# A change to a kernel

A Trainium2 kernel in raw Bass. Each change is traced through the code before it is run; then its result is given, and at the end why.

## The inputs

From the reference program:

~~~python
D_MODEL = 2048
BATCH = 1
SEQ = 512
DEPTH = 2
D_MIX = D_MODEL
BR = D_MIX // 4
CONV_A_WIDTH = 3
ATT_HEADS = 8
ATT_HEAD_DIM = BR // ATT_HEADS
DILATIONS = ((128, 1), (512, 4), (2048, 16))
BLK = 128
REL_BUCKETS = 32
REL_MAX_DIST = 2048
LRU_HEADS = 8
LRU_HEAD_DIM = BR // LRU_HEADS
CONV_C_WIDTH = 4
LRU_C = 8.0
S5_CH = 16
S5_GROUPS = BR // S5_CH
S5_STATE = 64
N_IN = 4 * BR + 4 * BR + 2 * BR + 2 * BR
ALPHA = (2 * DEPTH) ** 0.25
BETA = (8 * DEPTH) ** -0.25
LN_EPS = 1e-5
kernel_name = "hybrid_parallel_conv_dilattn_rglru_s5"
~~~

The reference program's inputs, by name, type and shape:

~~~text
x: float32 [1, 512, 2048]
c: float32 [1, 2048]
rel_bias: float32 [32, 8]
w_ada: float32 [2, 2048, 6144]
b_ada: float32 [2, 6144]
w_in: float32 [2, 2048, 6144]
conv_a: float32 [2, 3, 512]
conv_c: float32 [2, 4, 512]
conv_c_b: float32 [2, 512]
lru_wa: float32 [2, 8, 64, 64]
lru_ba: float32 [2, 512]
lru_wx: float32 [2, 8, 64, 64]
lru_bx: float32 [2, 512]
lru_lambda: float32 [2, 512]
s5_lam_re: float32 [2, 32, 64]
s5_lam_im: float32 [2, 32, 64]
s5_log_dt: float32 [2, 32]
s5_b_re: float32 [2, 32, 64, 16]
s5_b_im: float32 [2, 32, 64, 16]
s5_c_re: float32 [2, 32, 16, 64]
s5_c_im: float32 [2, 32, 16, 64]
s5_d: float32 [2, 512]
s5_w_glu: float32 [2, 512, 512]
s5_b_glu: float32 [2, 512]
w_out: float32 [2, 2048, 2048]
ln_g: float32 [2, 2048]
ln_b: float32 [2, 2048]
~~~

## The kernel

This version passes the check below. Parts that the changes do not touch are left out, as marked.

~~~python
import math
from contextlib import ExitStack
import numpy as np
import concourse.bass as bass
from concourse import mybir
F32 = mybir.dt.float32
F32R = mybir.dt.float32r
I32 = mybir.dt.int32
ALU = mybir.AluOpType
ACT = mybir.ActivationFunctionType
AX_X = mybir.AxisListType.X
P = 128
D = 2048
S = 512
DEPTH = 2
BR = D // 4
KT = D // P
CT = BR // P
ST = S // P
# ... lines 20 to 33 left out
UNITS = ("d_u", "c_x", "q", "k", "v", "c_g", "d_g", "a_c", "a_x", "b_g", "a_g", "a_b")
COLUMN = dict(a_b=0, a_c=1, a_x=2, a_g=3, q=4, k=5, v=6, b_g=7, c_x=8, c_g=9, d_u=10, d_g=11)
HALF = 2 * len(UNITS)
KH = KT // 2
NRAW, NHL = 3, 2
# ... lines 39 to 48 left out
EARLY = 4
EARLY_BANK = (5, 6, 0, 1)
EARLY_N = 2 * EARLY
DVE_LO = EARLY + 2
PRO_AT = [[(1, 3, 6), (1, 3, 5, 7), (1, 3, 5, 7), (1, 2, 4, 5, 7)], [()] * EARLY]
EARLY_TURN = ((3, 7, 4), (3, 7, 4))
# ... lines 55 to 72 left out
def half_unit(n, first=False):
# ... lines 74 to 76 left out
def unit_end(u, first=False):
    return EARLY + u if first and u < EARLY else 2 * u + 1
DRIVE = (((2, 0), (3, 0)), ((4, 1), (7, 0)), ((2, 1), (3, 1)), ((4, 2), (7, 2)))
class Signal:
    def __init__(self, sem, per=0, first=0):
        self.sem, self.per, self.first, self.local = sem, per, first, 0
    def at(self, n, step=0):
        return step * self.per + (self.first + n)
class Line:
    def __init__(self, eng):
        self.eng, self.step, self.last = eng, 0, None
# ... lines 88 to 95 left out
        self.step = step
        for s in sigs:
            s.local = 0
def trunk(nc, A, out):
    x_norm = nc.dram_tensor("x_norm_scratch", (S, D), F32, kind="Internal").ap()
    gate_rows_d = nc.dram_tensor("gate_rows_scratch", (DEPTH, D), F32, kind="Internal").ap()
    bias_rows_d = nc.dram_tensor("bias_rows_scratch", (HEADS, REPLICAS, 640), F32, kind="Internal").ap()
    with ExitStack() as ctx:
        def sb(name, shape, dt=F32):
            return ctx.enter_context(nc.sbuf_tensor(name, shape, dt))
        def signal(name, per=0, first=0):
            return Signal(ctx.enter_context(nc.semaphore(name)), per, first)
# ... lines 108 to 111 left out
        op_hi = [op[:, k, :] for k in range(KT)]
# ... lines 113 to 115 left out
        raw = sb("raw", [P, NRAW, KH * P])
        w_hi = sb("w_hi", [P, NHL, KH * P], F32R)
        w_lo = sb("w_lo", [P, NHL, KH * P], F32R)
# ... lines 119 to 189 left out
        rows = [late[:, 2 * l, P * l:P * l + 2 * P].rearrange("p (a b) -> p a b", a=2) for l in range(DEPTH)]
# ... lines 191 to 193 left out
        tmp = late[:, 3, 0:2 * P].rearrange("p (a l b) -> p a l b", a=8, l=DEPTH)
# ... lines 195 to 214 left out
        x_io = signal("x_io")
# ... lines 216 to 225 left out
        layers = []
        in_both = {}
        def both_layers(name, each):
            if name not in in_both:
                in_both[name] = signal(name)
            return Signal(in_both[name].sem, 0, each * len(layers))
        for l in range(DEPTH):
            s, n = Layer(), f"_{l}"
            s.raw_in = [signal(f"raw_in{i}" + n, HALF // NRAW * 16) for i in range(NRAW)]
# ... lines 235 to 241 stand in the diff
            free = [6, 6, 2, 2, 4, 6, 5, 4]
            s.full = [signal(f"full{b}" + n, full[b]) if full[b] else None for b in range(8)]
            s.free = [signal(f"free{b}" + n, free[b], 1) for b in range(8)]
            s.s5_in = signal("s5_in" + n, 64)
            s.mix_in = signal("mix_in" + n, 96)
            s.scale_sum = signal("scale_sum" + n) if l < DEPTH - 1 else None
            s.scale_kept = signal("scale_kept" + n) if l < DEPTH - 1 else None
# ... lines 249 to 271 left out
            s.op_hi = signal("op_hi_done" + n)
# ... lines 273 to 280 left out
            s.ln_in = signal("ln_in" + n) if l == DEPTH - 1 else None
# ... lines 282 to 286 left out
            s.xn = signal("xn" + n)
            layers.append(s)
# ... lines 289 to 292 left out
        xn_v = x_norm.rearrange("(s p) n -> p s n", p=P)
# ... lines 294 to 302 left out
        def _(sp):
# ... lines 304 to 306 left out
            def raw_load(l, step, n):
                s, (u, half) = layers[l], half_unit(n, l == 0 and step == 0)
                at = step * P + COLUMN[UNITS[u]] * BR
                sp.wait_ge(s.raw_used.sem, s.raw_used.at(n + 1 - NRAW, step))
                sp.dma_start(raw[:, n % NRAW, :].rearrange("p (k n) -> p k n", k=KH),
                             w_in_v[l, :, half * KH:(half + 1) * KH, at:at + P])\
                    .then_inc(s.raw_in[n % NRAW].sem, 16)
# ... lines 314 to 325 left out
            def x_load(half):
                w = slice(half * D // 2, (half + 1) * D // 2)
                sp.dma_start(z[:, :, w], x_v[:, :, w]).then_inc(x_io.sem, 16)
            for a in range(PRO_TILES):
                half, k = a // KT, a % KT
# ... lines 331 to 344 left out
            for l, s in enumerate(layers):
# ... lines 346 to 354 left out
                def bias_loads(step):
                    if step:
                        sp.wait_ge(s.to_act.sem, s.to_act.at(2, step - 1))
                    elif l:
                        sp.wait_ge(layers[l - 1].mm_done.sem, layers[l - 1].mm_done.at(W_OUT, CT))
# ... lines 360 to 372 left out
                if l == 0:
                    raw_load(0, 0, DVE_LO - 1)
# ... lines 375 to 383 left out
                for step in range(CT):
                    first = l == 0 and step == 0
                    for n in range(DVE_LO if first else 0, HALF):
                        if step or n >= NRAW:
                            raw_load(l, step, n)
                        if l and step == 0 and n == NRAW - 1:
# ... lines 390 to 395 stand in the diff
                            if n == 18:
                                bias_loads(step + 1)
                            if n == 22:
                                s5_loads(l, step + 1)
                        for place, at_half in enumerate(FIRST_ADA_AT if first else ADA_AT):
                            if (at_half if first else max(at_half, 2 - step)) == n:
                                ada_loads(step, place)
                def scale_pair(pair):
                    for a in (2 * pair, 2 * pair + 1):
                        at = 16 * P + S * (a // KT)
                        ada_load(a, CT, w_ada_v[l + 1, a % KT, :, at:at + S])
                for n in range(W_OUT):
                    chunk, kk = n // 8, OUT_K[n % 8]
                    sp.wait_ge(s.raw_used.sem, s.raw_used.at(n + 1 - NRAW, CT))
                    sp.dma_start(raw[:, n % NRAW, :].rearrange("p (k n) -> p k n", k=2),
                                 w_out_v[l, :, 2 * kk:2 * kk + 2, chunk * S:(chunk + 1) * S])\
                        .then_inc(s.raw_in[n % NRAW].sem, 16)
                    for pair in range(CT * KT // 2 if l < DEPTH - 1 else 0):
                        if n == (pair if pair < 2 else PAIRS_AT[pair - 2] + NRAW):
                            scale_pair(pair)
                    if n == NRAW - 1:
                        sp.wait_ge(s.step_end.sem, s.step_end.at(0, CT))
# ... lines 418 to 427 left out
                    if n == 10:
                        sp.wait_ge(s.op_hi.sem, 2 * KT)
                        sp.wait_ge(s.op_lo.sem, 2 * KT)
                        if l:
                            sp.wait_ge(x_io.sem, 16 * (2 + ST))
                        for t in range(ST):
                            sp.dma_start(z[:, t, :], (xn_v if l else x_v)[:, t, :]).then_inc(s.z_in.sem, 16)
                    for i, name in ((0, "ln_g"), (1, "ln_b")):
# ... lines 436 to 438 left out
                                .then_inc(s.z_in.sem, 16)
                        if l == DEPTH - 1 and n == 10 + ST + i:
                            for to in (ln_last[i], *((out_v[:, 0, :], out_v[:, 1, :]) if i else ())):
                                sp.dma_start(to, A[name][l].partition_broadcast(P)).then_inc(s.ln_in.sem, 16)
                if l < DEPTH - 1:
# ... lines 444 to 451 stand in the diff
                        sp.wait_ge(s.xn.sem, len(scaled_pieces) + i + 1)
                        sp.dma_start(out_v[:, t, a:b], z[:, t, a:b]).then_inc(out_dma.sem, 16)
                    sp.wait_ge(out_dma.sem, 16 * len(whole_pieces))
                    sp.wait_ge(sum_dma.sem, 16 * len(scaled_pieces))
        @block.gpsimd
        def _(pool):
            for sig in (*layers[0].from_one, *layers[1].from_one):
                pool.sem_inc(sig.sem, 1)
# ... lines 460 to 498 left out
            for l, s in enumerate(layers):
                pool.sem_inc(s.raw_used.sem, NRAW)
                def split_lo(n, step, ahead=0):
                    pool.wait_ge(s.neg_done.sem, s.neg_done.at(n + 1, step) + ahead * HALF)
                    pool.dma_start(w_lo[:, n % NHL, :], raw[:, n % NRAW, :], accum_op=ALU.add)\
                        .then_inc(s.lo_in[n % NHL].sem, 16)
                if l == 0:
                    pool.sem_inc(s.neg_done.sem, DVE_LO)
# ... lines 507 to 514 stand in the diff
            pool.wait_ge(layers[DEPTH - 1].ln_in.sem, 16 * 4)
            for i, (t, a, b) in enumerate(scaled_pieces):
                pool.wait_ge(scaled.sem, i + 1)
                pool.dma_start(out_v[:, t, a:b], z[:, t, a:b], accum_op=ALU.add).then_inc(sum_dma.sem, 16)
        @block.scalar
        def _(act):
            act.wait_ge(setup_dve.sem, 1)
            act.activation(cond[:, :], gate1[:, :], ACT.Tanh, scale=0.5).then_inc(setup_act.sem, 1)
# ... lines 523 to 533 left out
            for l in range(DEPTH):
# ... lines 535 to 538 left out
            act.activation(tmp[:, 2, :, 0:4], tmp[:, 2, :, 0:4], ACT.Exp).then_inc(setup_act.sem, 1)
            act.activation(tmp[:, 0, :, :], tmp[:, 0, :, :], ACT.Tanh, scale=0.5).then_inc(setup_act.sem, 1)
            act.activation(tmp[:, 5, :, :], tmp[:, 1, :, :], ACT.Sin, scale=TWO_PI).then_inc(setup_act.sem, 1)
            act.activation(tmp[:, 6, :, :], tmp[:, 1, :, :], ACT.Sin, scale=TWO_PI / 2).then_inc(setup_act.sem, 1)
            act.wait_ge(setup_dve.sem, 5)
# ... lines 544 to 563 stand in the diff
                def split_hi_first(n):
                    act.wait_ge(s.raw_in[n % NRAW].sem, 16 * (n // NRAW + 1))
                    act.wait_ge(s.hi_used.sem, n + 1)
                    if n >= NHL:
                        act.wait_ge(first_lo_done.sem, n + 1 - NHL)
                    act.activation(w_hi[:, n % NHL, :], raw[:, n % NRAW, :], ACT.Copy).then_inc(s.hi_done.sem, 1)
                def channel_bank(k):
                    return bank[3 + k % 4 if l else EARLY_TURN[k // KH][k % KH % 3]][:, :]
                def modulate(k):
                    act.wait_ge(s.h_bank.sem, k + 1)
                    act.wait_ge(s.hs.sem, 2 if l else k // KH + 1)
                    scale, shift = hs[:, 0, k:k + 1], hs[:, 1, k:k + 1]
                    act.activation(op_hi[k], channel_bank(k), ACT.Identity, scale=scale, bias=shift)\
                        .then_inc(s.op_hi.sem, 1)
# ... lines 578 to 581 left out
                    act.activation(hf[:, k % 2, :], channel_bank(k), ACT.Identity, scale=scale, bias=shift)\
                        .then_inc(s.hf_done.sem, 1)
                if l == 0:
                    for n in range(NHL):
                        split_hi_first(n)
                    for k in range(KH):
                        modulate(k)
                    for n in range(NHL, DVE_LO - 1):
                        split_hi_first(n)
                    for k in range(KH, KT):
                        modulate(k)
                    split_hi_first(DVE_LO - 1)
# ... lines 594 to 600 stand in the diff
                        return bank[EARLY_BANK[u] if first and u < EARLY else u % 2][:, :], s.free[u % 2]
                    def copy(name, dst, scale=1.0):
                        ps, free = unit(name)
                        act.activation(dst, ps, ACT.Copy, scale=scale).then_inc(free.sem, 1)
                    def gate(name, i, use):
                        ps, free = unit(name)
                        act.wait_ge(s.gate_used[i].sem, s.gate_used[i].at(use, ct))
                        act.activation(gt[:, i, :], ps, ACT.Tanh, scale=0.5)
                        act.activation(gx[:, i, :], ps, ACT.Copy).then_inc(free.sem, 1)
                    def exps(h):
                        act.wait_ge(s.to_act.sem, s.to_act.at(2, ct))
                        for t in range(ST):
                            i = ST * h + t
                            e = act.activation(prob_of[h][t], prob_of[h][t], ACT.Exp, bias=soft[:, 1, i:i + 1],
                                               scale=1.0, accum_out=soft[:, 2, i:i + 1])
                        e.then_inc(s.from_act.sem, 1)
                    def p_copy(g):
# ... lines 618 to 622 left out
                        for h in range(2):
                            act.wait_ge(s.full[5 + h].sem, s.full[5 + h].at(1 + ST + g + 1, ct))
                            act.activation(p_t[h][g % 2][:, 0:n], bank[5 + h][:, 0:n], ACT.Copy).then_inc(s.p_copy.sem, 1)
                    def lru():
                        act.wait_ge(s.full[5].sem, s.full[5].at(1, ct))
                        act.wait_ge(s.full[6].sem, s.full[6].at(1, ct))
                        act.activation(lru_s[0], bank[5][:, :], ACT.Tanh, scale=0.5,
                                       bias=lru_c[:, l, bass.ds(ct + 4, 1)]).then_inc(s.free[5].sem, 1)
                        act.activation(lru_s[1], bank[6][:, :], ACT.Tanh, scale=0.5,
                                       bias=lru_c[:, l, bass.ds(ct + 8, 1)]).then_inc(s.free[6].sem, 1)
                        act.wait_ge(s.free[5].sem, s.free[5].at(1, ct))
                        act.activation(lru_s[2], lru_s[0], ACT.Exp, scale=lru_c[:, l, bass.ds(ct + 12, 1)],
                                       bias=lru_c[:, l, bass.ds(ct + 12, 1)])
                        act.activation(lru_s[0], lru_s[0], ACT.Tanh, scale=lru_c[:, l, bass.ds(ct, 1)],
# ... lines 637 to 639 left out
                    def rotation():
                        act.wait_ge(s.to_act.sem, s.to_act.at(1, ct))
                        act.activation(rot[:, 0, :, :], rot[:, 0, :, :], ACT.Sin, scale=TWO_PI)
                        act.activation(rot[:, 1, :, :], rot[:, 1, :, :], ACT.Sin, scale=-TWO_PI,
                                       bias=consts[:, 0:1]).then_inc(s.from_act.sem, 1)
                        act.wait_ge(s.full[4].sem, s.full[4].at(1, ct))
                        act.activation(s5_w[:, :, :].rearrange("p a b -> p (a b)"), bank[4][:, :], ACT.Copy)\
                            .then_inc(s.free[4].sem, 1)
                    def after(name):
                        return unit_end(UNITS.index(name), first) + 2
# ... lines 650 to 656 stand in the diff
                            act.wait_ge(s.gate_used[1].sem, s.gate_used[1].at(0, ct))
                            act.activation(u_d, ps, ACT.Copy)
                            for h in range(2):
                                swapped = act.activation(u_swap[64 * h:64 * h + 64, :], ps[64 - 64 * h:128 - 64 * h, :], ACT.Copy)
                            swapped.then_inc(free.sem, 1)
# ... lines 662 to 667 left out
                        if n == 8 and not first:
# ... lines 669 to 671 left out
                        if n == EARLY + 5 and first:
# ... lines 673 to 675 left out
                        if n == 13:
                            act.wait_ge(s.full[7].sem, s.full[7].at(2, ct))
                            act.wait_ge(s.pv_done.sem, s.pv_done.at(0, ct))
                            act.activation(work[:, 10, :], bank[7][:, :], ACT.Copy).then_inc(s.free[7].sem, 1)
# ... lines 680 to 692 left out
                            act.wait_ge(s.c_done.sem, s.c_done.at(SQ, ct))
                            gate("b_g", 0, 1)
                        if n == 23:
                            gate("a_g", 1, 1)
                    split_hi(0, ct, 1)
# ... lines 698 to 706 stand in the diff
                    act.wait_ge(slot.sem, slot.at(16 * (n // NRAW + 1), CT))
                    if slot_of(n) < NHL:
                        act.wait_ge(s.hi_used.sem, s.hi_used.at(before(n), CT))
                        act.wait_ge(s.raw_used.sem, s.raw_used.at(before(n), CT))
                    act.activation(out_hi[slot_of(n)], raw[:, n % NRAW, :], ACT.Copy).then_inc(s.hi_done.sem, 1)
                def late_op_hi(m):
                    act.wait_ge(s.d_done.sem, s.d_done.at(m + 1))
                    act.activation(op_hi[12 + m], glu_t[:, m, :], ACT.Copy).then_inc(s.op_hi.sem, 1)
                act.wait_ge(s.mm_done.sem, s.mm_done.at(0, CT))
                for k in EARLY_K:
                    if k == 8:
                        act.wait_ge(s.gate_used[0].sem, s.gate_used[0].at(1, CT - 1))
                    if k == 4:
                        act.wait_ge(s.gate_used[0].sem, s.gate_used[0].at(2, CT - 1))
                    if k == 0:
                        act.wait_ge(s.gate_used[1].sem, s.gate_used[1].at(2, CT - 1))
                    act.activation(op_hi[k], y_t[:, k, :], ACT.Copy).then_inc(s.op_hi.sem, 1)
                for n in range(2, AHEAD_OF_GLU + NHL):
                    split_out(n)
                for m in range(4):
                    act.wait_ge(s.glu_mm.sem, s.glu_mm.at(m + 1))
                    act.activation(glu_t[:, m, :], bank[4 + m][:, :], ACT.Tanh, scale=0.5,
                                   bias=glu_hb[:, l, m:m + 1]).then_inc(s.glu_t.sem, 1)
                    if m:
                        late_op_hi(m - 1)
                late_op_hi(3)
                for n in range(AHEAD_OF_GLU + NHL, W_OUT):
# ... lines 734 to 745 stand in the diff
                            act.activation(z[:, t, a:b], z[:, t, a:b], ACT.Copy, scale=mv[:, t, 3:4]).then_inc(scaled.sem, 1)
        @block.tensor
        def _(pe):
            def turn(out_, in_, sig):
                n = in_.shape[0]
                return pe.transpose(out_, in_, ident[0:n, 0:n]).then_inc(sig.sem, 1)
            pe.sem_inc(layers[0].mm_done.sem, NHL)
            pe.sem_inc(layers[0].hi_used.sem, NHL)
# ... lines 754 to 756 left out
            def turn_parameters():
                pe.wait_ge(row_dma.sem, 16 * 14 * DEPTH)
                for l in range(DEPTH):
# ... lines 760 to 763 left out
                for l in range(DEPTH):
# ... lines 765 to 773 left out
            def turn_sums(half):
                if half == 0:
                    pe.wait_ge(setup_dve.sem, 3)
                else:
                    pe.wait_ge(layers[0].op_hi.sem, KH)
                    pe.wait_ge(layers[0].hf_odd.sem, KH // 2)
                    pe.wait_ge(layers[0].hf_done.sem, KH // 2)
                pe.wait_ge(sums_out.sem, half + 1)
                for j in range(4):
                    mm = pe.transpose(bank[4][:, P * j:P * (j + 1)], cond_sums[:, half, P * j:P * (j + 1)], ident[:, :])
# ... lines 784 to 788 left out
            for l, s in enumerate(layers):
                def lo_ready(n, step):
                    slot = s.lo_in[n % NHL]
                    pe.wait_ge(slot.sem, slot.at(16 * (n // NHL + 1), step))
                def channel(k):
                    if l:
                        to = bank[3 + k % 4]
                        if k >= 4:
                            pe.wait_ge(s.op_hi.sem, k - 3)
# ... lines 798 to 801 left out
                    else:
                        half, i = k // KH, k % KH
                        to = bank[EARLY_TURN[half][i % 3]]
                        pe.wait_ge(x_io.sem, 16 * (half + 1))
                        last = k - 3 if i >= 3 else KH * half - 1
                        if last >= 0:
                            pe.wait_ge(s.op_hi.sem, last + 1)
# ... lines 809 to 812 left out
                        if i == 2:
                            pe.wait_ge(s.hs.sem, half + 1)
# ... lines 815 to 817 left out
                def early_pass(n, tiles=()):
                    u, half = half_unit(n, True)
                    o, fresh = bank[EARLY_BANK[u]][:, :], u == 0
                    if fresh:
                        ahead = [k for k in range(2) if EARLY_TURN[half][k] != 2]
# ... lines 823 to 825 left out
                        for k in range(len(ahead), 2):
                            channel(KH * half + k)
                    pe.wait_ge(s.hi_done.sem, s.hi_done.at(n + 1))
                    for j in range(KH):
                        k, w = KH * half + j, slice(P * j, P * (j + 1))
                        if fresh:
                            pe.wait_ge(s.op_hi.sem, k + 1)
                        pe.matmul(o, w_hi[:, n % NHL, w], op_hi[k], start=k == 0, stop=False)
                        if fresh:
                            if j == 0:
                                pe.wait_ge(first_lo_done.sem, n + 1)
                            if j + 2 < KH:
                                channel(k + 2)
                            pe.wait_ge(s.op_lo.sem, k + 1)
                        mm = pe.matmul(o, w_hi[:, n % NHL, w], op_lo[k], start=False, stop=False)
                        if j == KH - 1:
                            mm.then_inc(s.hi_used.sem, 1)
                        if fresh:
                            mm = pe.matmul(o, w_lo[:, n % NHL, w], op_hi[k], start=False, stop=k == KT - 1)
                            if j == 0:
                                mm.then_inc(s.raw_used.sem, 1)
                            if j == KH - 1:
                                mm.then_inc(s.mm_done.sem, 1)
# ... lines 849 to 852 left out
                    if n < DVE_LO:
                        pe.wait_ge(first_lo_done.sem, n + 1)
                    else:
                        lo_ready(n, 0)
                    for j in range(KH):
                        k, w = KH * half + j, slice(P * j, P * (j + 1))
                        mm = pe.matmul(o, w_lo[:, n % NHL, w], op_hi[k], start=False, stop=k == KT - 1)
                        if j == 0:
                            mm.then_inc(s.raw_used.sem, 1)
                    mm.then_inc(s.mm_done.sem, 1)
                def first_unit():
                    pe.wait_ge(layers[l - 1].xn.sem, ST)
# ... lines 865 to 867 left out
                    pe.wait_ge(layers[l - 1].xn.sem, ST + 1)
                    pe.wait_ge(s.hi_done.sem, s.hi_done.at(2))
                    for k in range(KT):
                        n, j = k // KH, k % KH
                        w = slice(P * j, P * (j + 1))
# ... lines 873 to 879 stand in the diff
                        mm = pe.matmul(bank[0][:, :], w_hi[:, n, w], op_lo[k], start=False, stop=False)
                        if j == KH - 1:
                            mm.then_inc(s.hi_used.sem, 1)
                        mm = pe.matmul(bank[0][:, :], w_lo[:, n, w], op_hi[k], start=False, stop=k == KT - 1)
                        if j == 0:
                            mm.then_inc(s.raw_used.sem, 1)
                        if j == KH - 1:
                            mm.then_inc(s.mm_done.sem, 1)
                def step(ct, begun=False):
# ... lines 889 to 986 left out
                    between = [[] for _ in range(HALF)]
                    def put(n, part, *args):
                        between[n].append(lambda: part(*args))
                    first = l == 0 and begun
                    put(EARLY if first else 3, s5_turn)
                    put(EARLY + 3 if first else 6, lru_gates)
                    for q, at in enumerate((EARLY + 2 if first else 5, EARLY + 2 if first else 5, 12, 12)):
# ... lines 994 to 1001 left out
                    put(HALF - 1, ada_sum)
                    if first:
# ... lines 1004 to 1007 left out
                    elif begun:
                        first_unit()
                    for n in range(EARLY_N if first else 2 if begun else 0, HALF):
                        u, half = n // 2, n % 2
                        if half == 0:
                            is_free(u % 2, u // 2)
                        pe.wait_ge(s.hi_done.sem, s.hi_done.at(n + 1, ct))
                        o = bank[u % 2][:, :]
                        for j in range(KH):
                            k, w = half * KH + j, slice(P * j, P * (j + 1))
# ... lines 1018 to 1033 stand in the diff
                step(0, True)
                assert l or next(pro_tiles, None) is None
                with pe.Fori(1, CT) as ct:
                    step(ct)
                for b in range(4):
                    pe.wait_ge(s.free[b].sem, s.free[b].at(0, CT))
                def glu():
                    pe.wait_ge(s.glu_in.sem, s.glu_in.at(16))
                    pe.wait_ge(s.step_end.sem, s.step_end.at(0, CT))
# ... lines 1043 to 1047 left out
                def out_mm(n, t, x, w):
                    c, i = n // 8, n % 8
                    last = W_OUT - 2 if c == 3 and t == ST - 1 else 8 * c + 7
                    for j in range(2):
                        k = 2 * OUT_K[i] + j
                        if c == 0 and t == 0:
                            ready = s.op_lo if x is op_lo else s.op_hi
                            pe.wait_ge(ready.sem, KT + OP_PLACE[k] + 1)
                        mm = pe.matmul(bank[4 * (c % 2) + t][:, :], x[k][:, P * t:P * (t + 1)],
                                       w[slot_of(n)][:, S * j:S * (j + 1)],
                                       start=i == 0 and j == 0 and x is op_hi and w is out_hi,
                                       stop=n == last and j == 1 and w is out_lo)
                    return mm
                def w_lo_ready(n):
                    if n < NHL:
                        lo_ready(n, CT)
                    else:
                        pe.wait_ge(s.raw_used.sem, s.raw_used.at(n + 1, CT))
                for n in range(BY_TOKENS):
# ... lines 1067 to 1071 left out
                    pe.wait_ge(s.hi_done.sem, s.hi_done.at(n + 1, CT))
                    if n < NHL:
                        for t in range(ST):
                            out_mm(n, t, op_hi, out_hi)
                        w_lo_ready(n)
                        for t in range(ST):
                            mm = out_mm(n, t, op_hi, out_lo)
                        mm.then_inc(s.mm_done.sem, 1)
                        for t in range(ST):
                            mm = out_mm(n, t, op_lo, out_hi)
                        mm.then_inc(s.hi_used.sem, 1)
# ... lines 1083 to 1088 left out
                    mm.then_inc(s.hi_used.sem, 1)
# ... lines 1090 to 1094 left out
                    mm.then_inc(s.mm_done.sem, 1)
                for t in range(ST):
                    for n in range(BY_TOKENS, W_OUT):
                        if t == 0:
                            pe.wait_ge(s.hi_done.sem, s.hi_done.at(n + 1, CT))
                        out_mm(n, t, op_hi, out_hi)
                        mm = out_mm(n, t, op_lo, out_hi)
                    if l < DEPTH - 1 and t == ST - 1:
                        mm.then_inc(layers[l + 1].hi_used.sem, NHL)
                    for n in (28, 31, 29, 30) if t == ST - 1 else range(BY_TOKENS, W_OUT):
                        if t == 0:
                            pe.wait_ge(s.raw_used.sem, s.raw_used.at(n + 1, CT))
                        mm = out_mm(n, t, op_hi, out_lo)
                        if l < DEPTH - 1 and t == ST - 1 and n == W_OUT - 1:
                            mm.then_inc(layers[l + 1].mm_done.sem, NHL)
                    if t < ST - 1:
                        mm.then_inc(s.y_mm.sem, 1)
                mm.then_inc(s.mm_done.sem, W_OUT - BY_TOKENS)
                if l < DEPTH - 1:
                    pe.wait_ge(s.y_used.sem, 4 * ST - 1)
                    pe.wait_ge(s.xn.sem, ST - 1)
# ... lines 1116 to 1118 left out
                    pe.wait_ge(s.ada_used.sem, s.ada_used.at(4 * KT, CT))
# ... lines 1120 to 1126 left out
        def branch_loop(dve, l, s, line, own, tt, ts, stt, repeat, second_half=None):
            ADD, SUB, MUL = ALU.add, ALU.subtract, ALU.mult
            pr = {name: at for name, (at, _) in ROWS.items()}
            def dve_step(ct, first=False):
# ... lines 1131 to 1266 left out
                dve.wait_ge(x_io.sem, 16 * (2 + (ST if l else 0)))
# ... lines 1268 to 1321 left out
                dve.sem_inc(s.gate_used[0].sem, 1)
                s.gate_used[0].local += 1
                own(silu2(1, "a_g", gx[:, 1, :]), s.own)
                dve.wait_ge(s.mm_done.sem, s.mm_done.at(HALF, ct))
# ... lines 1326 to 1342 left out
        def _(dve):
# ... lines 1344 to 1347 left out
            def tt(o, a, b, op):
                return dve.tensor_tensor(o, a, b, op)
# ... lines 1350 to 1357 left out
            ADD, SUB, MUL = ALU.add, ALU.subtract, ALU.mult
            dt_done = Signal(setup_own.sem, 0, 0)
            steps = Signal(setup_dve.sem, 0, 0)
            for s in layers:
                dve.sem_inc(s.ada_used.sem, ADA_RING)
# ... lines 1363 to 1372 left out
            dve.wait_ge(row_dma.sem, 16 * 14 * DEPTH)
# ... lines 1374 to 1440 left out
            def first_lo(n):
                s = layers[0]
                dve.wait_ge(s.hi_done.sem, n + 1)
                dve.wait_ge(s.mm_done.sem, n + 1)
                tt(w_lo[:, n % NHL, :], raw[:, n % NRAW, :], w_hi[:, n % NHL, :].bitcast(F32), SUB)\
                    .then_inc(first_lo_done.sem, 1)
            def conditioning(half):
                at = KH * half
                dve.wait_ge(pro_used.sem, KT * (half + 1))
                dve.tensor_copy(cond_sums[:, half, :], bank[2][:, :]).then_inc(sums_out.sem, 1)
# ... lines 1451 to 1453 left out
                dve.wait_ge(sums_turned.sem, half + 1)
                own(tt(columns(hs[:, 1, at:at + KH]), sums[:, 0:2, :], columns(ada_b[:, 0, at:at + KH]), ADD), sched)
                own(stt(columns(hs[:, 0, at:at + KH]), sums[:, 2:4, :], 1.0, columns(ada_b[:, 0, KT + at:KT + at + KH]),
                        ADD, ADD), sched)
                dve.sem_inc(layers[0].hs.sem, 1)
            for l, s in enumerate(layers):
                def modulated(k):
                    source = bank[3 + k % 4 if l else EARLY_TURN[k // KH][k % KH % 3]][:, :]
                    if k % 2:
                        dve.wait_ge(s.op_hi.sem, k + 1)
# ... lines 1464 to 1469 left out
                    dve.wait_ge(s.op_hi.sem, k + 1)
                    tt(op_lo[k], hf[:, k % 2, :], op_hi[k].bitcast(F32), SUB).then_inc(s.op_lo.sem, 1)
                def all_modulated():
                    dve.wait_ge(s.op_lo.sem, KT)
                    dve.wait_ge(s.op_hi.sem, KT)
                def second_half():
                    for n in range(NHL + 2, DVE_LO - 1):
                        first_lo(n)
                    conditioning(1)
                    for k in range(KH, KT):
                        modulated(k)
                    first_lo(DVE_LO - 1)
                    all_modulated()
                if l == 0:
# ... lines 1484 to 1486 left out
                    for k in range(KH):
                        modulated(k)
                    for n in range(NHL, NHL + 2):
                        first_lo(n)
                    branch_loop(dve, l, s, line, own, tt, ts, stt, repeat, second_half)
                else:
# ... lines 1493 to 1498 stand in the diff
                def split_lo(n):
                    dve.wait_ge(s.hi_done.sem, s.hi_done.at(n + 1, CT))
                    if slot_of(n) < NHL:
                        dve.wait_ge(s.mm_done.sem, s.mm_done.at(before(n), CT))
                    tt(out_lo[slot_of(n)], raw[:, n % NRAW, :], out_hi[slot_of(n)].bitcast(F32), SUB)\
                        .then_inc(s.raw_used.sem, 1)
                def scale_pair(pair):
                    for a in (2 * pair, 2 * pair + 1):
                        c, k, ring = a // KT, a % KT, s.ada_in[a % ADA_RING]
                        src = ada_in[:, a % ADA_RING, :]
                        dve.wait_ge(ring.sem, ring.at(16 * (a // ADA_RING + 1), CT))
                        if k:
                            dve.wait_ge(s.ada_used.sem, s.ada_used.at(a, CT))
# ... lines 1512 to 1514 left out
                def normed(c, t):
                    w = slice(S * c, S * (c + 1))
                    own(tt(z[:, t, w], z[:, t, w], ln_prev[:, 0, w], MUL), post)
                    own(tt(z[:, t, w], z[:, t, w], ln_prev[:, 1, w], ADD), post)
                def evict(c, t):
                    w = slice(S * c, S * (c + 1))
                    if t < ST - 1:
                        dve.wait_ge(s.y_mm.sem, 3 * c + t + 1)
                    else:
                        dve.wait_ge(s.mm_done.sem, s.mm_done.at(8 * (c + 1), CT))
# ... lines 1525 to 1530 left out
                def split_op(k):
                    dve.wait_ge(s.op_hi.sem, KT + OP_PLACE[k] + 1)
                    y = glu_t[:, k - 12, :] if k >= 12 else y_t[:, k, :]
                    tt(op_lo[k], y, op_hi[k].bitcast(F32), SUB).then_inc(s.op_lo.sem, 1)
                def next_scales(ready):
                    to = layers[l + 1]
# ... lines 1537 to 1559 left out
                for i in range(NHL):
                    dve.wait_ge(s.lo_in[i].sem, s.lo_in[i].at(16, CT))
                    dve.sem_inc(s.raw_used.sem, 1)
# ... lines 1563 to 1599 left out
                for t in range(ST):
                    evict(3, t)
                    if l == DEPTH - 1:
                        line.settle()
                        for of, a, b in scaled_pieces + whole_pieces:
# ... lines 1605 to 1607 left out
                            if t < 2 and a:
                                weighed.then_inc(s.xn.sem, 1)
                                continue
                            own(weighed, post)
                            if a == 0:
                                dve.wait_ge(s.std.sem, t + 1)
                                root = dve.reciprocal(mv[:, t, 3:4], mv[:, t, 2:3])
                                if t < 2:
                                    root.then_inc(s.xn.sem, 1)
                                    continue
                                own(root, post)
                            stt(z[:, t, a:b], z[:, t, a:b], mv[:, t, 3:4], ln_last[1][:, a:b], MUL, ADD)\
                                .then_inc(s.xn.sem, 1)
# ... lines 1621 to 1623 left out
                    for a, b in ((0, D),) if t < ST - 1 else ((0, S), (S, D)):
                        ts(z[:, t, a:b], z[:, t, a:b], mv[:, t, 0:1], SUB, mv[:, t, 3:4], MUL).then_inc(s.xn.sem, 1)
                        if b == S:
                            next_scales(True)
                dve.wait_ge(s.xn.sem, ST + 1 if l < DEPTH - 1 else len(scaled_pieces + whole_pieces))
# ... lines 1629 to 1643 left out
~~~

## The check

Each version is built for the chip and then run in the instruction-level simulator with its race detector on. The run must end, and the outputs must be finite and agree with the reference within bounds. A version can fail by a data race, a semaphore race, a deadlock, NaN or inf, wrong values, a read of memory that it has not written, or a refusal by the build. The simulator fills memory that was never written with NaN and refuses most reads of bytes that still belong to an earlier tile.

## Change 1, to the kernel above

~~~diff
--- before.py
+++ after.py
@@ -235,7 +235,7 @@
             s.hi_done = signal("hi_done" + n, HALF)
             s.hi_used = signal("hi_used" + n, HALF, NHL)
             s.neg_done = signal("neg_done" + n, HALF)
-            s.lo_in = [signal(f"lo_in{i}" + n, HALF // NHL * 16, 0 if l else -16 * ((DVE_LO + NHL - 1 - i) // NHL)) for i in range(NHL)]
+            s.lo_in = [signal(f"lo_in{i}" + n, HALF // NHL * 16, -16 if l else -16 * ((DVE_LO + NHL - 1 - i) // NHL)) for i in range(NHL)]
             s.raw_used = signal("raw_used" + n, HALF, NRAW)
             s.mm_done = signal("mm_done" + n, HALF, NHL)
             full = [0, 0, 2, 2, 3, 9, 8, 3]
@@ -390,6 +390,9 @@
                             s5_loads(l, 0)
                             lru_loads(0)
                             bias_loads(0)
+                            for t in range(2, ST):
+                                sp.wait_ge(layers[l - 1].xn.sem, t + 1 + t // (ST - 1))
+                                sp.dma_start(xn_v[:, t, :], z[:, t, :]).then_inc(x_io.sem, 16)
                         if step < CT - 1:
                             if n == 12:
                                 lru_loads(step + 1)
@@ -444,8 +447,8 @@
                     sp.wait_ge(s.raw_used.sem, s.raw_used.at(W_OUT, CT))
                     for n in range(NRAW):
                         raw_load(l + 1, 0, n)
-                    for t in range(ST):
-                        sp.wait_ge(s.xn.sem, t + 1 + t // (ST - 1))
+                    for t in range(2):
+                        sp.wait_ge(s.xn.sem, t + 1)
                         sp.dma_start(xn_v[:, t, :], z[:, t, :]).then_inc(x_io.sem, 16)
                 else:
                     for i, (t, a, b) in enumerate(whole_pieces):
@@ -507,8 +510,9 @@
                 else:
                     split_lo(0, 0)
                     split_lo(1, 0)
+                    pool.sem_inc(s.neg_done.sem, NHL)
                 for step in range(CT):
-                    for n in range(2 if l or step else DVE_LO, HALF):
+                    for n in range(2 if step else 2 * NHL if l else DVE_LO, HALF):
                         split_lo(n, step)
                     split_lo(0, step, 1)
                     split_lo(1, step, 1)
@@ -544,20 +548,21 @@
             act.activation(tmp[:, 3, :, 0:4], tmp[:, 3, :, 0:4], ACT.Ln).then_inc(setup_act.sem, 1)
             act.wait_ge(setup_act.sem, 7)
             act.activation(tmp[:, 4, :, 0:4], tmp[:, 3, :, 0:4], ACT.Tanh, scale=0.5).then_inc(setup_act.sem, 1)
-            def first_splits(s):
-                for n in range(NHL):
-                    act.wait_ge(s.raw_in[n].sem, 16)
-                    act.wait_ge(s.hi_used.sem, NHL)
-                    act.activation(w_hi[:, n, :], raw[:, n, :], ACT.Copy).then_inc(s.hi_done.sem, 1)
-                for n in range(NHL):
-                    act.wait_ge(s.mm_done.sem, NHL)
-                    act.activation(w_lo[:, n, :], raw[:, n, :], ACT.Copy, scale=-1.0).then_inc(s.neg_done.sem, 1)
+            def first_hi(s, n):
+                act.wait_ge(s.raw_in[n].sem, 16)
+                act.wait_ge(s.hi_used.sem, NHL)
+                act.activation(w_hi[:, n, :], raw[:, n, :], ACT.Copy).then_inc(s.hi_done.sem, 1)
+            def first_neg(s, n):
+                act.wait_ge(s.mm_done.sem, NHL)
+                act.activation(w_lo[:, n, :], raw[:, n, :], ACT.Copy, scale=-1.0).then_inc(s.neg_done.sem, 1)
             for l, s in enumerate(layers):
-                def split_hi(n, step, ahead=0):
+                def split_hi(n, step, ahead=0, negate=True):
                     slot = s.raw_in[n % NRAW]
                     act.wait_ge(slot.sem, slot.at(16 * (n // NRAW + 1), step) + ahead * slot.per)
                     act.wait_ge(s.hi_used.sem, s.hi_used.at(n + 1 - NHL, step) + ahead * HALF)
                     act.activation(w_hi[:, n % NHL, :], raw[:, n % NRAW, :], ACT.Copy).then_inc(s.hi_done.sem, 1)
+                    if not negate:
+                        return
                     act.wait_ge(s.mm_done.sem, s.mm_done.at(n + 1 - NHL, step) + ahead * HALF)
                     act.activation(w_lo[:, n % NHL, :], raw[:, n % NRAW, :], ACT.Copy, scale=-1.0)\
                         .then_inc(s.neg_done.sem, 1)
@@ -594,7 +599,7 @@
                 else:
                     for k in range(KT):
                         modulate(k)
-                def act_step(ct, first=False):
+                def act_step(ct, first=False, negate_from=0):
                     def unit(name):
                         u = UNITS.index(name)
                         act.wait_ge(s.mm_done.sem, s.mm_done.at(unit_end(u, first) + 1, ct))
@@ -650,7 +655,9 @@
                     for n in range(DVE_LO if first else 2, HALF):
                         if first and n < DVE_LO + NHL:
                             act.wait_ge(first_lo_done.sem, n + 1 - NHL)
-                        split_hi(n, ct)
+                        if negate_from <= n < negate_from + NHL and negate_from:
+                            act.wait_ge(s.raw_used.sem, s.raw_used.at(n + 1 - NHL))
+                        split_hi(n, ct, 0, n >= negate_from)
                         if n == after("d_u"):
                             act.wait_ge(s.free[4].sem, s.free[4].at(0, ct))
                             ps, free = unit("d_u")
@@ -698,9 +705,8 @@
                     split_hi(1, ct, 1)
                     act.wait_ge(s.to_act.sem, s.to_act.at(3, ct))
                     act.activation(gel, gel, ACT.Tanh, scale=GELU_C).then_inc(s.from_act.sem, 1)
-                if l == 0:
-                    act_step(0, True)
-                with act.Fori(1 if l == 0 else 0, CT) as ct:
+                act_step(0, l == 0, 2 * NHL if l else 0)
+                with act.Fori(1, CT) as ct:
                     act_step(ct)
                 def split_out(n):
                     slot = s.raw_in[n % NRAW]
@@ -734,12 +740,16 @@
                     split_out(n)
                 for t in range(ST):
                     if l < DEPTH - 1 and t == ST - 1:
-                        first_splits(layers[l + 1])
+                        first_hi(layers[l + 1], 0)
+                        first_neg(layers[l + 1], 0)
+                        first_hi(layers[l + 1], 1)
                         act.wait_ge(s.scale_sum.sem, 1)
                         act.activation(scale_sums, bank[0][:, :], ACT.Copy).then_inc(s.scale_kept.sem, 1)
                     act.wait_ge(s.var.sem, t + 1)
                     act.activation(mv[:, t, 2:3], mv[:, t, 1:2], ACT.Sqrt, bias=consts[:, 1:2], scale=1.0)\
                         .then_inc(s.std.sem, 1)
+                    if l < DEPTH - 1 and t == ST - 1:
+                        first_neg(layers[l + 1], 1)
                     for i, (of, a, b) in enumerate(scaled_pieces if l == DEPTH - 1 else ()):
                         if of == t:
                             act.wait_ge(s.xn.sem, i + 1)
@@ -873,7 +883,7 @@
                         pe.wait_ge(s.op_hi.sem, k + 1)
                         pe.matmul(bank[0][:, :], w_hi[:, n, w], op_hi[k], start=k == 0, stop=False)
                         if j == 0:
-                            lo_ready(n, 0)
+                            pe.wait_ge(s.lo_in[n].sem, 16)
                         if k + 4 < KT:
                             channel(k + 4)
                         pe.wait_ge(s.op_lo.sem, k + 1)
@@ -1018,16 +1028,17 @@
                             pe.matmul(o, w_hi[:, n % NHL, w], op_hi[k], start=k == 0, stop=False)
                             mm = pe.matmul(o, w_hi[:, n % NHL, w], op_lo[k], start=False, stop=False)
                         mm.then_inc(s.hi_used.sem, 1)
-                        if begun and not first and n == 2:
-                            continue
-                        for m in (2, 3) if begun and not first and n == 3 else (n,):
-                            lo_ready(m, ct)
-                            for j in range(KH):
-                                k, w = m % 2 * KH + j, slice(P * j, P * (j + 1))
-                                mm = pe.matmul(o, w_lo[:, m % NHL, w], op_hi[k], start=False, stop=k == KT - 1)
-                                if j == 0:
-                                    mm.then_inc(s.raw_used.sem, 1)
-                            mm.then_inc(s.mm_done.sem, 1)
+                        by_dve = begun and not first and n < 2 * NHL
+                        if by_dve:
+                            pe.wait_ge(s.raw_used.sem, s.raw_used.at(n + 1))
+                        else:
+                            lo_ready(n, ct)
+                        for j in range(KH):
+                            k, w = half * KH + j, slice(P * j, P * (j + 1))
+                            mm = pe.matmul(o, w_lo[:, n % NHL, w], op_hi[k], start=False, stop=k == KT - 1)
+                            if j == 0 and not by_dve:
+                                mm.then_inc(s.raw_used.sem, 1)
+                        mm.then_inc(s.mm_done.sem, 1)
                         for part in between[n]:
                             part()
                 pro_tiles = iter(range(KT, PRO_TILES))
@@ -1493,6 +1504,12 @@
                     dve.wait_ge(s.hs.sem, 2)
                     for k in range(KT):
                         modulated(k)
+                    for n in range(NHL, 2 * NHL):
+                        dve.wait_ge(s.hi_done.sem, s.hi_done.at(n + 1))
+                        dve.wait_ge(s.mm_done.sem, s.mm_done.at(n + 1 - NHL))
+                        dve.wait_ge(s.raw_used.sem, s.raw_used.at(n))
+                        tt(w_lo[:, n % NHL, :], raw[:, n % NRAW, :], w_hi[:, n % NHL, :].bitcast(F32), SUB)\
+                            .then_inc(s.raw_used.sem, 1)
                     all_modulated()
                     branch_loop(dve, l, s, line, own, tt, ts, stt, repeat)
                 post = Signal(s.post.sem, 0, 0)
~~~

### Trace

1. Hunks in order.
 - `lo_in` first value for l=1: 0 becomes -16.
 - SP: stores `xn_v[:, t, :]` for t=2,3 move from the tail of layer 0 to layer 1, step 0, n=2, after `bias_loads(0)`.
 - Tail store loop cut to t=0,1.
 - Pool: `neg_done` += 2 for l=1, and step 0 starts at n=4.
 - Act: `first_splits` becomes `first_hi`/`first_neg`, and `split_hi` gains `negate`.
 - `act_step` gains `negate_from`. Step 0 waits on `raw_used` at n=4,5 and skips the negation at n=2,3.
 - Layer 1's step 0 is peeled out of the `Fori`.
 - Tail order becomes hi0, neg0, hi1, sums copy, Sqrt, neg1.
 - PE: `first_unit` waits 16 directly, and n=2,3 wait on `raw_used`.
 - DVE: two new `tt` into `w_lo` for n=2,3.

2. `lo_in`, layer 1. per is 24//2*16 = 192. Slot 0 receives n=0, then 4, 6, ..., 22 (ten), then the next step's 0: 12 DMAs, 192. `at(16*(n//2+1), 0)` with first -16 gives 32 at n=4, the count after DMAs 0 and 4, and 192 at n=22 minus 16 = 176, which is 11 DMAs. Step 1, n=0: 192-16+16 = 192, correct. At CT: 768, which equals 48 DMAs. Slot 1 is alike. For n=0,1 of step 0, `at` would give 0, and the replacement `pe.wait_ge(s.lo_in[n].sem, 16)` supplies the true value. DVE's `s.lo_in[i].at(16, CT)` also reads 768. Layer 0 keeps -48 for both slots.

3. `neg_done`, layer 1. Act adds 1 each for n=0,1; pool passes its waits for 1 and 2, then adds 2; Act adds at n=4, giving 5. `split_lo(4, 0)` waits `at(5)` = 5. Can 5 be met without Act's n=4? Everything else makes 4, and Act's increments come in FIFO order, so no. The look-ahead `split_lo(0, 0, 1)` waits 1+24 = 25: 2+2+20+1 = 25. The two early waits precede pool's own increment, so that increment cannot satisfy them. The conditional range parses as 2 for later steps, 4 for l=1, 6 for l=0.

4. `raw_used`, layer 1, first is 3. Pool gives 3; `first_unit` gives 4 and 5 at n=0,1. DVE n=2 waits `at(2)` = 5 and makes 6; n=3 waits `at(3)` = 6 and makes 7. PE waits `at(3)` = 6 and `at(4)` = 7, and does not increment there. At n=4 PE makes 8, after having waited for 7. So the value counts the releases in strict order, and no other increment can stand in for one. Later totals match the old ones, since each half still contributes exactly one.

5. `raw` reuse. SP loads n=5 into slot 2 after `at(3)` = 6, the DVE increment for n=2. DVE had waited `hi_done.at(3)`, so Act's read is covered too. n=6 into slot 0 waits 7, covering n=3. n=3 and n=4 wait 4 and 5 from PE, whose lo matmuls follow the pool DMA through `lo_in`, and that follows Act's negations. Closed.

6. `w_hi` reuse: a new reader, DVE, exists for n=2,3. Does Act overwrite slot 0 at n=4 under it? `hi_used.at(3)` covers only PE. The added `act.wait_ge(s.raw_used.sem, s.raw_used.at(n + 1 - NHL))` is 6 at n=4 and 7 at n=5, and stands ahead of `split_hi`. At n=6 the slot's previous content was negated by Act from `raw`, so DVE is no reader.

7. `w_lo` reuse. DVE n=2 writes slot 0 after `mm_done.at(1)` = 3: two initial, one from `first_unit`'s n=0 last matmul. n=3 waits 4. PE reads them after 6 and 7. Act's negation at n=4 waits `mm_done.at(3)` = 5, after PE's n=2 lo matmuls. The pool DMA of n=0 landed before PE's n=0. The operands (SBUF, float32 raw, bitcast w_hi, float32r output) repeat the form in `first_lo`, on full partitions.

8. Does DVE's new place block anyone? It stands after all sixteen `modulated(k)`, so `first_unit` has all its `op_lo` and can finish and give `mm_done` 4. `hi_done.at(4)` needs Act's hi for n=3. Act's n=2 and n=3 wait only on `raw_in` and `hi_used`, and the `d_u` copy with its `gate_used`/`free[4]` waits comes after the n=3 split, as `after("d_u")` = 1+2 = 3. `raw_in` for n=3 needs SP past the moved stores, checked next.

9. Moved stores. SP waits `xn` 3 for t=2 and 5 for t=3 (3+1+1). DVE gives these at the layer-0 tail, needing Act's Sqrt for t=3. Act before it needs `raw_in` of layer 1 n=0,1 (issued earlier by SP), `hi_used`/`mm_done` at 2 from PE's last output matmuls, and `scale_sum`. None needs SP's later loads on printed lines. `x_io` reaches 16*6 in total as before, and DVE waits 96 within its branch work; the `z_in` reload also waits 96. Might `s5_loads(1,0)` or `lru_loads(0)` wait on `x_io` at 96, which would now hang? Their bodies are left out. `bias_loads(0)` shows only a wait on `mm_done.at(W_OUT, CT)`, met by the layer-0 output matmuls.

10. Act tail. `first_neg(1)` now follows Sqrt t=3. `first_unit` uses n=1 lo only from k=8, and its `hi_done.at(2)` comes from hi0 and hi1, both issued earlier. Does bank 0, read by the `scale_sums` copy, stay safe from `first_unit`? PE waits `xn` ST+1 = 5, which DVE produces after `std` 4, from a Sqrt later in Act's FIFO than the copy. Closed.

11. PE n=2,3. Both halves write `bank[1]`; k=0 starts at n=2, k=15 stops at n=3, and the order hi, lo, hi, lo keeps one accumulation group. The old `continue` also skipped `between[2]`; now it runs. Printed `put` places for this case are 3, 6, 5, 5, 12, 12 and 23; the others are left out. Had a needed part sat there, the earlier version would have dropped it.

12. Peeled Act step: `act_step(0, False, 4)` then `Fori(1, CT)`. With `first` false, `unit` uses `u % 2` banks and `after` uses 2u+1, as the loop did at ct=0. `bass.ds(ct + 4, 1)` with an integer was already used for layer 0. For later steps `negate_from` is 0, so the guard is false and the negation always runs.

13. Weighing: every printed count closes. The riskiest new access is DVE's read of `w_hi` and `raw` for n=2,3, closed by Act's `raw_used` wait and SP's existing `raw_used` wait. Residual doubt lies in the unseen load bodies and hidden PE parts. The forecast is that the version should pass.

Verdict before the run: it passes the check (chance of passing: 83 in 100).

### Result

The version passed the check. It also gave the right result on a Trainium2 chip.

## Why change 1 passed

A near version failed with a data race:

~~~text
RaceCondition: Single-core race (core 0)
WRITE(w_hi) without proper synchronization with prior op READ(w_hi) which is DVE instruction #1272, but this WRITE is only synchronized with DVE instructions through #1271.
Prior Instruction I-11461 : DVE TensorTensor wait:S[raw_used_1]>=5 out=[dt.float32r@w_lo_set:[[2048, 128], [1, 1024]]] in=[dt.float32@raw_set+2048:[[3072, 128], [1, 1024]], dt.float32@w_hi_set:[[2048, 128], [1, 1024]]] op=AluOpType.subtract  update:S[raw_used_1]++1
[cut]
~~~

From that version to this one:

~~~diff
--- before.py
+++ after.py
@@ -656,4 +656,6 @@
                         if first and n < DVE_LO + NHL:
                             act.wait_ge(first_lo_done.sem, n + 1 - NHL)
+                        if negate_from <= n < negate_from + NHL and negate_from:
+                            act.wait_ge(s.raw_used.sem, s.raw_used.at(n + 1 - NHL))
                         split_hi(n, ct, 0, n >= negate_from)
                         if n == after("d_u"):
~~~

The most fragile place is `w_hi` slot 0. The change makes DVE read it through `tt(w_lo[:, n % NHL, :], raw[:, n % NRAW, :], w_hi[:, n % NHL, :].bitcast(F32), SUB)` at n=2. Act overwrites it at n=4, and `split_hi` waits there on `hi_used.at(3)`, which shows only that PE has finished its w_hi matmuls.

The added `act.wait_ge(s.raw_used.sem, s.raw_used.at(n + 1 - NHL))` closes this. At n=4 it waits for 3+3 = 6 and at n=5 for 7, the values that the two DVE subtractions produce.

The near version lacks exactly this guard. Its message names the reader: a DVE subtract waiting `raw_used_1` >= 5, with `raw_set+2048` (slot 2) and `w_hi` slot 0 as inputs, which is n=2. The write was synchronized with DVE only through #1271, while the read is #1272. The cut message does not print the writer; it is likely Act's n=4 copy.

The deciding rule, that the write needs a wait covering DVE's read, comes from the message. The architecture page agrees that engines synchronize only through semaphores. In the earlier kernel the residual of layer 1's input-weight halves came from Act's negation of `raw` plus the Pool DMA, so DVE did not read `w_hi` for those halves. The near version on the chip is not run.

The trace in hindsight. The forecast was right. Step 6 decided it: it asked whether Act overwrites slot 0 under the new DVE reader, noted that `hi_used.at(3)` "covers only PE", and closed it with `raw_used` 6 and 7. The near version's race is that hazard. Steps 4, 5 and 7 recount correctly: DVE waits 5 and 6, SP's load of n=5 waits 6, DVE's `mm_done` waits are 3 and 4. Step 9 left open the bodies of `s5_loads` and `lru_loads`, and step 11 the unseen `put` places; the pass settles that neither hangs nor spoils the result in this build.

To carry over. When work moves to another engine and that engine now reads a buffer slot, check that the slot's next writer waits on a semaphore raised by the new reader, or by an engine that has itself waited for that read; a wait on an old reader's release that does not follow the new read, as `hi_used` here, does not cover it.
